# A change to a kernel

A Trainium2 kernel in Tile. Each change is traced through the code before it is run; then its result is given, and at the end why.

## The inputs

From the reference program:

~~~python
D_MODEL = 1024
BATCH = 1
SEQ = 512
DEPTH = 2
GRID_W = 64
CTX_LEN = 256
EPS = 1e-6
ROPE_BASE = 10000.0
ATTN_BLOCK = 128
A_HEADS = 4
A_DK = 128
A_DV = 128
A_WIDTH = A_HEADS * A_DK
HGRN_CHUNK = 16
B_HEADS = 4
B_HALF = 64
B_DV = 2 * B_HALF
B_WIDTH = B_HEADS * B_DV
EVEN_IN = 5 * A_WIDTH + 3 * B_WIDTH
C_HEADS = 16
C_KV_HEADS = 4
C_HEAD_DIM = 64
C_WINDOW = 128
ODD_IN = (C_HEADS + 2 * C_KV_HEADS) * C_HEAD_DIM
N_EXPERTS = 16
N_GROUPS = 4
EXPERTS_PER_GROUP = N_EXPERTS // N_GROUPS
TOP_K = 2
D_EXPERT = 1024
MOE_BLOCK = 128
N_EVEN = (DEPTH + 1) // 2
N_ODD = DEPTH // 2
kernel_name = 'hybrid_hgrn2_diffattn_swa_groupmoe_dit'
F32 = jnp.float32
_drawn_inputs = setup_inputs
def setup_inputs(seed: int = 0) -> dict:
    key = jax.random.key(seed)
    ks = jax.random.split(key, 24)
    d = D_MODEL
    nrm = jax.random.normal
    return {
        'x': nrm(ks[0], (BATCH, SEQ, d), F32),
        'c': nrm(ks[1], (BATCH, d), F32),
        'ctx': nrm(ks[2], (BATCH, CTX_LEN, d), F32),
        'c_ctx': nrm(ks[3], (d,), F32),
        'ada_w': nrm(ks[4], (DEPTH, d, 6 * d), F32) * (0.5 * d ** -0.5),
        'ada_b': nrm(ks[5], (DEPTH, 6 * d), F32) * 0.02,
        'norm_mix_g': 1.0 + 0.02 * nrm(ks[6], (DEPTH, d), F32),
        'norm_ffn_g': 1.0 + 0.02 * nrm(ks[7], (DEPTH, d), F32),
        'even_w_in': nrm(ks[8], (N_EVEN, d, EVEN_IN), F32) * d ** -0.5,
        'even_w_out': nrm(ks[9], (N_EVEN, A_WIDTH + B_WIDTH, d), F32) * (A_WIDTH + B_WIDTH) ** -0.5,
        'hgrn_lb_logits': 0.1 * nrm(ks[10], (DEPTH + 1, 2, A_WIDTH), F32),
        'hgrn_onorm_g': 1.0 + 0.02 * nrm(ks[11], (N_EVEN, A_DV), F32),
        'diff_lambda': 0.1 * nrm(ks[12], (N_EVEN, 4, B_HALF), F32),
        'diff_subln_g': 1.0 + 0.02 * nrm(ks[13], (N_EVEN, B_DV), F32),
        'odd_w_qkv': nrm(ks[14], (N_ODD, d, ODD_IN), F32) * d ** -0.5,
        'odd_w_out': nrm(ks[15], (N_ODD, C_HEADS * C_HEAD_DIM, d), F32) * (C_HEADS * C_HEAD_DIM) ** -0.5,
        'swa_sink': 0.5 * nrm(ks[16], (N_ODD, C_HEADS), F32),
        'router_w': nrm(ks[17], (d, N_EXPERTS), F32) * d ** -0.5,
        'router_b': 0.01 * nrm(ks[18], (N_EXPERTS,), F32),
        'moe_w_gate': nrm(ks[19], (DEPTH, N_EXPERTS, d, D_EXPERT), F32) * d ** -0.5,
        'moe_w_up': nrm(ks[20], (DEPTH, N_EXPERTS, d, D_EXPERT), F32) * d ** -0.5,
        'moe_w_down': nrm(ks[21], (DEPTH, N_EXPERTS, D_EXPERT, d), F32) * D_EXPERT ** -0.5,
        'final_norm_g': 1.0 + 0.02 * nrm(ks[22], (d,), F32),
    }
def setup_inputs(seed=0):
    import zlib
    import numpy as np
    out = dict(_drawn_inputs(seed))
    spreads = {}
    factors = {'norm_mix_g': 2.731,
     'hgrn_lb_logits': 8.0,
     'hgrn_onorm_g': 3.161,
     'diff_subln_g': 3.577,
     'swa_sink': 64.0,
     'final_norm_g': 8.117}
    for name, (base, spread) in spreads.items():
        noise = np.random.default_rng([zlib.crc32(name.encode()), seed]).standard_normal(out[name].shape)
        drawn = base * np.exp(spread * noise) if base else spread * noise
        out[name] = __import__('jax').numpy.asarray(drawn.astype(out[name].dtype))
    for name, factor in factors.items():
        out[name] = (out[name] * factor).astype(out[name].dtype)
    return out
~~~

## The kernel

This version passes the check below. Parts that the changes do not touch are left out, as marked.

~~~python
from contextlib import ExitStack, nullcontext
import numpy as np
import concourse.bass as bass
import concourse.tile as tile
from concourse import mybir
from concourse.bass import ds
FT = mybir.dt.float32
FR = mybir.dt.float32r
BF = mybir.dt.bfloat16
I32 = mybir.dt.int32
U8 = mybir.dt.uint8
AF = mybir.ActivationFunctionType
OP = mybir.AluOpType
# ... lines 14 to 16 left out
D = 1024
SEQ = 512
CTX = 256
NT = 6
NL = 4
EPS = 1e-6
NE = 16
OVMAX = 12
ROOM = [(5, 1, 3), (2, 4, 1, 3)]
BRIEF = [True, False]
# ... lines 27 to 32 stand in the diff
        ranks = sorted(range(1, 16), key=lambda s: (-sum(sizes[s]), s))
        self.order = [15] + [ranks.index(s) for s in range(1, 16)]
# ... lines 35 to 43 stand in the diff
    Plan([(128,)] * 3 + [(64,), (128,)] * 6 + [(64,)]),
]
def const_arrays():
    c = {}
# ... lines 48 to 86 left out
def body(tc, a):
    nc = tc.nc
    V, S, G, T = nc.vector, nc.scalar, nc.gpsimd, nc.tensor
    off = const_arrays()[2]
    def row_bc(ap, n, offset=0):
        return bass.AP(tensor=ap.tensor, offset=ap.offset + offset, ap=[[0, 128], [1, n]])
    with ExitStack() as top:
        cp = top.enter_context(tc.tile_pool(name="const", bufs=1))
        dp = top.enter_context(tc.tile_pool(name="dram", bufs=1, space=DRAM))
        rawp = top.enter_context(tc.tile_pool(name="raw", bufs=4))
        wp = top.enter_context(tc.tile_pool(name="wp", bufs=4))
        wx = top.enter_context(tc.tile_pool(name="wx", bufs=1))
# ... lines 99 to 107 left out
        zero = cp.tile([128, 8], FT, name="zero")
        V.memset(zero, 0.0)
        nbs = [x.nb for x in PLANS]
        YD = dp.tile([(max(nbs) + OVMAX) * 128, D], FT, name="YD")
# ... lines 112 to 120 left out
        def load_raw(ap, pool=None, eng=nc.sync, order=False):
            shape = list(ap.shape)
            n = int(np.prod(shape[1:]))
            raw = (pool or rawp).tile([128, 2048], FT, name="raw", tag="w" if pool is wx else "raw")
            v = raw[:, :n]
            if len(shape) < 4:
                if len(shape) == 3:
                    v = v.rearrange("p (a b) -> p a b", a=shape[1])
                i = eng.dma_start(v, ap)
                if order or eng is not nc.sync:
                    tc.keep_in_program_order(i)
            else:
                v = v.rearrange("p (a b c) -> p a b c", a=shape[1], b=shape[2])
                for i in range(shape[2]):
                    nc.sync.dma_start(v[:, :, i], ap[:, :, i])
            return v
        newest, after = [None], []
        nsplit, raw_in_wx = [0], [False]
        def split(raw):
            k, n = raw.shape[1], int(np.prod(raw.shape[2:]))
            step = min(k, 1024 // n)
            out = []
            for k0 in range(0, k, step):
                src = raw[:, k0:k0 + step]
                nsplit[0] += 1
                if nsplit[0] % 5 == 0 and not raw_in_wx[0]:
                    t = wx.tile([128, 2048], FR, name="w")
                    parts = [t[:, x:x + step * n] for x in (0, 1024)]
                else:
                    parts = [wp.tile([128, 1024], FR, name=x)[:, :step * n] for x in ("wh", "wl")]
                if len(raw.shape) == 4:
                    v = [x.rearrange("p (k a b) -> p k a b", k=step, a=raw.shape[2]) for x in parts]
                else:
                    v = [x.rearrange("p (k a) -> p k a", k=step) for x in parts]
                S.activation(v[0], src, AF.Copy)
                with tc.issue_after(after[0].ins) if after else nullcontext():
                    newest[0] = V.tensor_sub(v[1], src, v[0].bitcast(FT))
                f = [x.rearrange("p (k a) -> p k a", k=step) for x in parts]
                out += [(f[0][:, i], f[1][:, i]) for i in range(step)]
            return out
        def finish(gen):
            while True:
                try:
                    next(gen)
                except StopIteration as e:
                    return e.value
# ... lines 167 to 170 left out
        def conditioning():
            with tc.tile_pool(name="cnd", bufs=1) as p, tc.tile_pool(name="cndp", bufs=1, space=PSUM) as pp:
# ... lines 173 to 181 left out
        def ada_group(pool, acc, li, grp, burst=2, bufs=2):
# ... lines 183 to 193 left out
            raws = [load_raw(w[:, k:k + 1]) for k in range(min(burst, 4))]
            kb = 7 if li and burst == 2 else 1
            row = pool.tile([128, 512], FT, name="mrow", bufs=bufs)
            for k in range(8):
                if k % burst == 0:
                    ps = acc()
                raw = raws.pop(0)
# ... lines 201 to 207 left out
                ahead = k + min(burst, 4)
# ... lines 209 to 217 left out
            src = row if burst < 8 else ps
# ... lines 219 to 226 left out
        def mod_bc(pool, li, part, v, name, bufs=None):
# ... lines 228 to 243 left out
                pt = pp.tile([128, 512], FT, name="acc").rearrange("p (a b) -> p a b", a=4)
# ... lines 245 to 256 left out
        def ada_first(pool, acc, li, burst=2, bufs=2):
# ... lines 258 to 289 left out
        def doubled(pool, k, n, bufs=None):
# ... lines 291 to 302 left out
        def even_mixer(modT1, streams):
            w_in = a["even_w_in"][0].rearrange("(k p) n -> p k n", p=128)
            with ExitStack() as es:
                hp = es.enter_context(tc.tile_pool(name="eh", bufs=1))
                wc = es.enter_context(tc.tile_pool(name="ec", bufs=2))
# ... lines 308 to 314 left out
                    return pp.tile([128, 512], FT, name="acc")
# ... lines 316 to 592 left out
                def b_at(ex, r, k0, n):
                    at = wk.tile([128, 768], FT, name="at")
# ... lines 595 to 617 left out
                def b_out(xs, x_in, acc, wo):
                    ws = [split(load_raw(w_out[:, 4:8, 512 * c:512 * c + 512])) for c in range(2)]
                    yrs = {}
                    def load(t):
                        if t < NT:
                            yrs[t] = wo.tile([128, 512], FT, name="yr")
                            S.dma_start(yrs[t], YC[128 * t:128 * t + 128, 512:])
                            x_in(t)
# ... lines 626 to 645 left out
                with tc.tile_pool(name="eb", bufs=2, reuse_waits="tile") as wk:
                    vts, qTs, kTs, parts, ys = {}, {}, {}, {}, {}
                    last = 4 * NT
                    def proj(j):
# ... lines 650 to 662 left out
                        parts[j] = b_parts(ps, vts[h], t)
                    def turn(j):
                        h, t = divmod(j, NT)
                        if j >= last:
                            return
                        if t == 0:
                            qTs[h] = wk.tile([128, 2, 768], FR, name="qT")
                            kTs[h] = wk.tile([128, 2, 2, 768], FR, name="kT")
                        b_turn(parts.pop(j), qTs[h], kTs[h], t)
# ... lines 672 to 678 stand in the diff
                            G.dma_start(YD[128 * b:128 * b + 128, :], YD[128 * clear[0]:128 * clear[0] + 128, :])
                    proj(0)
                    for j in range(1, NT + 1):
                        proj(j)
                        turn(j - 1)
                    gen = a_proj(0, None, wk, True)
                    def ada_early():
                        for grp in (1, 2):
                            yield from ada_group(wk, acc, 0, grp, bufs=1)
                        modT1.append((yield from ada_first(wk, acc, 1, bufs=1)))
                    ada = ada_early()
                    nxt = b_scores(qTs[0], kTs[0], 0)
                    for j in range(last):
                        h, t = divmod(j, NT)
                        if t == 0:
                            ys[h] = wc.tile([128, NT, 128], FT, name="ya", bufs=1)
                        at = b_at(*nxt)
# ... lines 696 to 720 left out
                with tc.tile_pool(name="ea", bufs=2, reuse_waits="tile") as wk:
# ... lines 722 to 730 left out
                    for h in range(4):
                        cur, nxt = nxt, []
                        if h < 3:
                            y = wc.tile([128, NT, 128], FT, name="ya", bufs=1)
                            gen = a_proj(h + 1, nxt, wk)
                        else:
                            h0.release()
                            xs, x_in = streams()
                            wo = tc.alloc_tile_pool(name="wo", bufs=2, side="right")
                            y = wo.tile([128, NT, 128], FT, name="y3", bufs=1)
                            gen = b_out(xs, x_in, acc, wo)
# ... lines 742 to 797 left out
        def odd_mixer(xs, raws, combine, modT, yT_pool):
            w = a["odd_w_qkv"][0].rearrange("(k p) n -> p k n", p=128)
            with ExitStack() as es:
# ... lines 801 to 811 left out
                    ps = pp.tile([128, 512], FT, name="acc")
# ... lines 813 to 816 left out
                def load(c, eng=nc.sync):
                    return [load_raw(w[:, 4 * kh:4 * kh + 4, 512 * c:512 * c + 512], eng=eng) for kh in range(2)]
                def parts(raws):
                    return [x for raw in raws for x in split(raw)]
# ... lines 821 to 825 left out
                        pt = pp.tile([128, 512], FT, name="acc")
# ... lines 827 to 832 left out
                    pt = pp.tile([128, 512], FT, name="acc")
# ... lines 834 to 837 left out
                with tc.tile_pool(name="qpp", bufs=4, space=PSUM) as pp:
                    with tc.tile_pool(name="qc", bufs=2) as wk:
# ... lines 840 to 859 left out
                    qp_ = es.enter_context(tc.tile_pool(name="qq", bufs=1))
                    qq = qp_.tile([128, NL, 1024], FT, name="qq")
                    with tc.tile_pool(name="qr", bufs=2) as wk:
# ... lines 863 to 880 left out
                    return pp.tile([128, 512], FT, name="acc")
# ... lines 882 to 884 left out
                def scores(u, i):
                    G, t = divmod(u, NL)
                    h = 4 * G + i
                    b0, b1 = span(u)
                    nb = b1 - b0 + 1
# ... lines 890 to 939 left out
                for u in range(4 * NL):
                    G, t = divmod(u, NL)
                    b0, b1 = span(u)
                    blocks = [4, 5] + list(range(b0, b1 + 1))
# ... lines 944 to 947 left out
                    for j in range(nk + 2):
                        if j < nk:
# ... lines 950 to 952 left out
                            at = wk.tile([128, 512], FT, name="at", bufs=4)
# ... lines 954 to 960 left out
                        if j < 4 and u + 1 < 4 * NL:
                            scores(u + 1, j)
                        b = j - 2
                        if b >= 0:
                            for i in range(2):
                                T.matmul(po[64 * i:64 * i + 64], vt[:, blocks[b], 64 * G:64 * G + 64],
                                         ats[b].rearrange("p (j i q) -> p j i q", j=2, i=2)[:, :, i], start=b == 0,
                                         stop=b == nk - 1, tile_position=(0, 64 * i))
                    next(ada, None)
                    V.tensor_mul(yT[:, 2 * G:2 * G + 2, 128 * t:128 * t + 128], po, rb.rearrange("p (j q) -> p j q", j=2))
                    soft.pop(u)
                    if t in (1, 2) and G < 3:
# ... lines 973 to 984 stand in the diff
                G.indirect_dma_start(out=y, out_offset=None, in_=YD[:, :], compute_op=OP.add if c or one else OP.bypass,
                                     in_offset=bass.IndirectOffsetOnAxis(ap=ix[c][:, t:t + 1], axis=0))
            def spread(o, cols):
# ... lines 988 to 993 left out
            def gates():
                if one:
                    g2.append(keep.tile([128, D], FT, name="g210", tag="xh0"))
                    spread(g2[0], gcol[:, :8])
                    return
                for v in range(2):
                    g2.append(keep.tile([128, D], FT, name=f"g2{li}{v}", tag=("xh0", "xl0")[v]))
                    S.dma_start(g2[v], row_bc(MOD[li], D, v * 6 * D + 5 * D))
            wg, wu, wd = (a[n][li] for n in ("moe_w_gate", "moe_w_up", "moe_w_down"))
            H = dp.tile([nt * 128, D], FT, name=f"H{li}")
            sh = [128, nt, 16]
            dsi = [keep.tile([128, nt], I32, name=f"dsi{li}{c}") for c in range(2)]
            dse = [keep.tile([128, nt], I32, name=f"dse{li}{c}") for c in range(2)]
            raw_in_wx[0] = True
            with ExitStack() as es:
                kp = es.enter_context(tc.tile_pool(name=f"mk_{li}", bufs=1))
                psum = es.enter_context(tc.tile_pool(name=f"mps{li}", bufs=6, space=PSUM))
                def tp(shape):
                    return psum.tile(shape, FT, name="tp", bufs=2)
                def acc():
                    return psum.tile([128, 512], FT, name="acc")
                NBT = NB + OVMAX
                if one:
                    gcol = kp.tile([128, 16], FT, name="gcol")
                esi = kp.tile([128, 16], I32, name="esi")
                eoi = kp.tile([128, 16], I32, name="eoi")
# ... lines 1020 to 1028 stand in the diff
                    i = G.indirect_dma_start(out=xg[:rows], out_offset=None, in_=H[:, :], in_offset=bass.IndirectOffsetOnAxis(ap=ix, axis=0))
                    if not in_loop:
                        tc.keep_in_program_order(i)
# ... lines 1032 to 1041 stand in the diff
                    v = src.rearrange("p (u x j) -> p u j x", x=128, j=2)
                    for i in range(k):
                        T.transpose(pt[:, i], v[:, i // 2, i % 2], ident[:m, :m])
                    return pt
                def parts(pt, oh, ol):
                    S.activation(oh, pt, AF.Copy)
                    V.tensor_sub(ol, pt, oh.bitcast(FT))
# ... lines 1049 to 1060 stand in the diff
                        late.setdefault((step, pe), []).append(fn)
                    def do(step, pe):
                        for fn in late.pop((step, pe), []):
                            fn()
                    def gather(p, first, step):
                        b, m = p["b"], p["m"]
                        def get():
# ... lines 1068 to 1075 stand in the diff
                            p["ix"] = (rowi if m == 128 else again[m][:, 0])[:, b:b + 1]
                            p["xg"] = fetch(rowi[:m, b:b + 1], p["n"] % 2 == 0, m)
                        def turn(q):
# ... lines 1079 to 1085 stand in the diff
                        def store(q):
                            if m < 128:
                                p["x"] = wk2.tile([128, 8, m], FT, name="xn", tag="xh" if one else "xn", bufs=1)
                                halves(p["x"], p["pt"])
                            else:
                                parts(p["pt"], *(p[x][:, 4 * q:4 * q + 4] for x in ("xh", "xl")))
                        at(first, False, get)
                        for q in range(2 if m == 128 else 1):
                            at(step + q, True, lambda q=q: turn(q))
                            at(step + 1 + q, False, lambda q=q: store(q))
                    slots, n = [], 0
# ... lines 1097 to 1103 stand in the diff
                    total = 12 * len(slots)
                    ahead, raws, regs = {}, {}, {}
                    def expert(s):
                        e = experts[s]
                        if callable(e):
                            e = regs[s] = regs[s] if s in regs else e()
                        return e
                    def load(u, eng=nc.sync, order=False):
                        s, q = divmod(u, 12)
# ... lines 1113 to 1123 stand in the diff
                    def unit(u):
                        if u not in raws:
                            raws[u] = ahead.pop(u) if u in ahead else load(u)
                        return raws[u]
                    def weights(i):
                        s, q = divmod(i, 12)
                        m, kh, c = q // 2 % 2, q % 2, q // 4
                        if slots[s][0]["m"] < 128:
                            return [], [unit(i)]
                        if q >= 8:
                            return split(unit(i)), [unit(i)]
                        if in_loop:
                            return split(part(m, kh, c)), []
                        rs = [unit(12 * s + 4 * m + 2 * kh + x) for x in range(2)]
                        return [w for r in rs for w in split(r[:, :, 512 * c:512 * c + 512])], rs
                    def hidden(p, c, step):
                        pg, pu = p["ps"]
                        def vec():
                            if c == 0:
                                p["h"] = [wk.tile([128, 8, 128], FR, name=x, bufs=1) for x in ("hh", "hl")]
                            sg = wk.tile([128, 512], FT, name="sg", bufs=1 if one else 2)
                            S.activation(sg, pg, AF.Silu)
                            V.tensor_mul(sg, sg, pu)
                            p["sg"] = sg
                        def turn():
                            p["pt"] = turned(p["sg"])
                        at(step, False, vec)
                        at(step, True, turn)
                        at(step + 1, False, lambda: parts(p["pt"], *(x[:, 4 * c:4 * c + 4] for x in p["h"])))
                    def hidden_thin(p, step):
                        pg, pu = p["ps"]
                        m = p["m"]
                        def vec():
                            sg = wk.tile([128, 512], FT, name="sg", bufs=1 if one else 2)[:, :8 * m]
                            S.activation(sg, pg[:, :8 * m], AF.Silu)
                            V.tensor_mul(sg, sg, pu[:, :8 * m])
                            p["sg"] = sg
                        def turn():
                            p["pt"] = turned(p["sg"])
                        def store():
                            p["h"] = wk.tile([128, 8, m], FT, name="hn", tag="hh" if one else "hn", bufs=1)
                            halves(p["h"].rearrange("p (r i) t -> p i r t", r=128 // m), p["pt"].rearrange("p i (r t) -> p i r t", t=m))
                        if step is None:
                            vec()
# ... lines 1168 to 1180 left out
                    def pick(p, step):
                        def vec():
                            rf = p["ix"]
                            if p["m"] == 128:
                                rf = wk.tile([128, 1], FT, name="rf", bufs=1)
                                V.tensor_copy(rf, p["ix"])
                            p["P"] = wk.tile([128, 512], FT, name="P", tag="sg", bufs=1 if one else 2)
                            for t in EARLY:
                                V.tensor_scalar(p["P"][:, 128 * t:128 * t + 128], C("iota"), 128.0 * t, rf[:, 0:1], OP.add, OP.is_equal)
# ... lines 1190 to 1195 left out
                    def y_tile():
                        return wk2.tile([128, 8, 128], FT, name="y", bufs=1 if one else 2).rearrange("p a b -> p (a b)")
# ... lines 1198 to 1200 left out
                            V.scalar_tensor_tensor(y[rows, at_], po, p["sw"][rows], g2[0][rows, cs], OP.mult, OP.mult)
# ... lines 1202 to 1216 left out
                    def direct(p, step):
                        def vec():
                            p["y"] = gated(p)
                            if not one:
                                store_rows(p, weighted(p))
                        def add():
                            for t in EARLY:
                                for _, rows, at_, cs in pieces(p):
# ... lines 1225 to 1227 left out
                                    V.tensor_add(xs[t][:, cs], xs[t][:, cs], ps)
                                if one:
                                    finale(t)
                        at(step, False, vec)
                        at(step, True, add)
                    def result(p, step):
# ... lines 1234 to 1239 stand in the diff
                                if in_loop:
                                    gather(p, -lead, -lead + 3)
                                else:
                                    p.update(sw=roww[:, p["b"]:p["b"] + 1], xh=x0[0], xl=x0[1])
                                continue
                            turns.append(12 * s - 5 + 2 * x if one else max(12 * s - 5 + 2 * x, 10))
                            gather(p, turns[-3] + 2 if p["n"] > 2 else 4 if p["n"] == 1 else 9, turns[-1])
                    for step in range(-lead, 0):
                        do(step, False)
                        do(step, True)
                    if not in_loop:
                        for eng, us in zip((nc.sync, G), AHEAD[li]):
                            for u in us:
                                ahead[u] = load(u, eng, True)
                    ws = weights(0)
                    for i in range(total + 2):
# ... lines 1256 to 1258 left out
                        if i < total:
# ... lines 1260 to 1263 left out
                            last = s == len(slots) - 1
# ... lines 1265 to 1270 left out
                            for p in ps_:
                                if p["m"] == 128:
                                    for k, (wh, wl) in enumerate(split_):
                                        if q < 8:
                                            kk = 4 * kh + k
                                            mm3(p["ps"][m], p["xh"][:, kk], p["xl"][:, kk], wh, wl, kk == 0, kk == 7)
# ... lines 1277 to 1281 left out
                                elif not whole or not 4 <= q < 8:
                                    for x, raw in enumerate(as_is):
                                        for j in range(2):
                                            kk = (4 * kh + 2 * x if whole and q < 8 else 2 * (q % 4)) + j
                                            o = p["ps"][(m if whole else q // 4) if q < 8 else 0]
                                            thin(o, (p["x"] if q < 8 else p["h"])[:, kk], raw[:, j], kk == 0, kk == 7)
                            for p in ps_:
                                if p["m"] == 128 and q in (3, 7):
                                    hidden(p, c, i + 1)
                                elif p["m"] < 128 and q == (3 if whole else 7):
                                    if whole:
# ... lines 1293 to 1302 stand in the diff
                with ExitStack() as rs:
                    rp = rs.enter_context(tc.tile_pool(name=f"rt{li}", bufs=1))
                    hs = rs.enter_context(ExitStack())
# ... lines 1306 to 1389 left out
                    for x, bufs in enumerate(ROOM[li]):
                        room.append(tc.alloc_tile_pool(name=f"mr{li}{x}", bufs=bufs, side="right", reuse_waits="tile"))
# ... lines 1392 to 1462 left out
                    ix = kp.tile([128, 1], I32, name="ix0")
# ... lines 1464 to 1475 left out
                    V.tensor_copy(esi, red(tt(es_, inner(e16), OP.mult, q3), OP.add, q2))
                    eq = tt(outer(rank), inner(e16), OP.is_equal, q3)
                    base = red(tt(eq, inner(C(f"base{li}")), OP.mult, q3), OP.add, q2)
                    alloc = red(tt(eq, inner(C(f"alloc{li}")), OP.mult, q3), OP.add, q2)
                    ov = tt(cn, alloc, OP.subtract, q2)
                    top = tt(alloc, base, OP.add, q2)
                    s6 = [128, 16, 6]
                    om = stt(e16[:, None, :6].to_broadcast(s6), 128.0, ov[:, :, None].to_broadcast(s6), OP.mult, OP.is_lt, s6)
                    ovb = red(om, OP.add, q2)
                    ovs = red(tt(inner(ovb), tt(outer(e16), inner(e16), OP.is_gt, q3), OP.mult, q3), OP.add, q2)
                    ove = tt(ovs, ovb, OP.add, q2)
                    V.tensor_copy(nov, ove[:, 15:16])
# ... lines 1488 to 1494 stand in the diff
                    de = tt(de, base[:, None, :].to_broadcast(sh), OP.add)
                    n2 = [128, 2, nt]
                    dst = tl(n2)
                    for c in range(2):
                        red(tt(ohs[c], de, OP.mult), OP.add, [128, nt], dst[:, c])
                        V.tensor_copy(dsi[c], dst[:, c])
                        V.tensor_scalar(dse[c], dst[:, c], float(ZERO), None, OP.min)
# ... lines 1502 to 1512 left out
                    gen = run([(lambda s=s: nc.sync.value_load(esi[0:1, s:s + 1], min_val=0, max_val=15)) if s else 0 for s in range(16)],
# ... lines 1514 to 1523 left out
                    row = stt(red(ge, OP.add, [128, 2 * nt]), -128.0, dv, OP.mult, OP.add, [128, 2 * nt])
# ... lines 1525 to 1527 left out
                    n4 = [128, 2 * nt, NBT, 5]
                    pv = hq.tile(n4, BF, name="pv")
                    V.tensor_tensor(pv, ohb[:, :, :, None].to_broadcast(n4),
                                    val.rearrange("p c t i -> p (c t) i")[:, :, None, :].to_broadcast(n4), OP.mult)
                    tb = tp([128, NBT, 5])
                    for i in range(2 * nt):
                        T.matmul(tb, ohr[:, i], pv[:, i], start=i == 0, stop=i == 2 * nt - 1)
                    tbs = tl([128, NBT, 2])
# ... lines 1536 to 1593 stand in the diff
                    ys[u] = wk.tile([128, D], FT, name="yg", bufs=4)
                for c in range(2):
                    for u in new:
                        fetch_y(u, c, ys[u], dsi)
                if t not in EARLY:
                    V.tensor_mul(ys[t], ys[t], g2[t // NL])
                    V.tensor_add(xs[t], xs[t], ys[t])
# ... lines 1601 to 1612 left out
        xs = [None] * NT
        def streams():
            xp = tc.alloc_tile_pool(name="xs", bufs=1, side="right")
            top.callback(xp.release)
            xcp.append(tc.alloc_tile_pool(name="xc", bufs=1, side="right"))
            for t in range(NT):
                xs[t] = (xp if t < NL else xcp[0]).tile([128, D], FT, name=f"xs{t}")
            return xs, lambda t: S.dma_start(xs[t], x_src(t))
        wo, y3, gains = even_mixer(modT1, streams)
        keep = top.enter_context(tc.tile_pool(name="keep", bufs=1))
        def tiles(t):
            return slice(128 * t, 128 * t + 128)
        def y_of(yT, yp):
            def f(wk, t, q):
                yh, yl = (x[:, 4 * q:4 * q + 4] for x in yp[t])
                if (t, q) not in done:
                    done.append((t, q))
                    src = yT[:, 4 * q:4 * q + 4, tiles(t)]
                    S.activation(yh, src, AF.Copy)
                    V.tensor_sub(yl, src, yh.bitcast(FT))
                return yh, yl
            done = []
            return f
# ... lines 1636 to 1642 stand in the diff
            dump("x2_0", NT)
            xcp[0].release()
            yTp.append(tc.alloc_tile_pool(name="yT", bufs=1, side="right"))
            yTp.append(yTp[0].tile([128, 8, 512], FT, name="yT"))
            return yTp[1]
        odd_mixer(xs, raws, combine0, modT1[0], yT_pool)
        yp = tc.alloc_tile_pool(name="yp", bufs=1, side="right")
        y_get = y_of(yTp[1], [[yp.tile([128, 8, 128], FR, name=f"{x}{t}") for x in ("yTh", "yTl")] for t in range(NL)])
        w1 = a["odd_w_out"][0].rearrange("(k p) n -> p k n", p=128)
        ffn(
            1, NL, xs, keep,
# ... lines 1654 to 1658 left out
def kernel(**inputs):
# ... lines 1660 to 1663 left out
    consts, masks, _ = const_arrays()
# ... lines 1665 to 1673 left out
~~~

## The check

Each version is built for the chip and then run in the instruction-level simulator with its race detector on. The run must end, and the outputs must be finite and agree with the reference within bounds. A version can fail by a data race, a semaphore race, a deadlock, NaN or inf, wrong values, a read of memory that it has not written, or a refusal by the build. The simulator fills memory that was never written with NaN and refuses most reads of bytes that still belong to an earlier tile. Tile gives a tile its slot at its first write; tiles of one tag take their slots in the order in which the code first writes them, while other ready work may be reordered; a deadlock over slots is found when the kernel is built.

## Change 1, to the kernel above

~~~diff
--- before.py
+++ after.py
@@ -27,6 +27,8 @@
 FIRST = ["00009111333112", "009311002222444"]
 ROUND = ["00009111112", "009311002222444"]
 AHEAD = [(range(11), range(11, 12)), (range(12), range(0))]
+LOOP_AFTER = [range(12, 20), range(12, 21)]
+LOOP_POOL = [1, 2]
 class Plan:
     def __init__(self, sizes):
         self.sizes = sizes
@@ -35,9 +37,10 @@
         self.base, self.alloc, self.blocks = np.zeros(16), np.zeros(16), []
         self.nb = 0
         for s in range(16):
-            self.base[self.order[s]] = 128 * self.nb
+            b = self.nb + (OVMAX if s == 15 else 0)
+            self.base[self.order[s]] = 128 * b
             self.alloc[self.order[s]] = sum(sizes[s])
-            self.blocks.append([self.nb + x for x in range(len(sizes[s]))])
+            self.blocks.append([b + x for x in range(len(sizes[s]))])
             self.nb += len(sizes[s])
 PLANS = [
     Plan([(128,)] * 5 + [(128, 32)] + [(128,)] * 2 + [(64,)] + [(128,)] * 2 + [(128, 32)] + [(128,)] * 3 + [(64,)]),
@@ -672,7 +675,7 @@
                     z = wk.tile([128, 768], FT, name="z", tag="at")[:, :256]
                     G.memset(z, 0.0)
                     thin = {b for x in PLANS for bs, ms in zip(x.blocks, x.sizes) for b, m in zip(bs, ms) if m < 128}
-                    clear = sorted(thin | set(range(min(nbs), max(nbs) + OVMAX)))
+                    clear = sorted(thin | set(range(min(nbs) - 1, max(nbs) + OVMAX)))
                     G.dma_start(YD[128 * clear[0]:128 * clear[0] + 128, :].rearrange("p (a b) -> p a b", a=4), z[:, None, :].to_broadcast([128, 4, 256]))
                     def clear_next(n):
                         for b in clear[1 + 2 * n:3 + 2 * n]:
@@ -973,12 +976,12 @@
                         keys(G + 1, t - 1)
                     if u + 2 < 4 * NL:
                         queries(u + 2)
-        def ffn(li, nt, xs, keep, project, after_project, before_loop):
+        def ffn(li, nt, xs, keep, project, after_project, at_end):
             plan = PLANS[li]
             NB = plan.nb
             one = nt <= NL
-            EARLY = range(nt if one else 2)
-            ZERO = (NB - 1) * 128
+            EARLY = range(NL)
+            ZERO = (NB - 1 + OVMAX) * 128
             g2 = []
             ys = {}
             def fetch_y(t, c, y, ix):
@@ -1020,9 +1023,9 @@
                 nov = kp.tile([128, 1], I32, name="nov")
                 rowi = kp.tile([128, NBT], I32, name="rowi")
                 roww = kp.tile([128, NBT], FT, name="roww")
-                tab = kp.tile([128, 2, NB], FT, name="tab")
+                tab = kp.tile([128, 2, NBT], FT, name="tab")
                 sizes = sorted({m for x in plan.sizes for m in x if m < 128})
-                again = {m: kp.tile([128, 2, NB], FT, name=f"again{m}") for m in sizes}
+                again = {m: kp.tile([128, 2, NBT], FT, name=f"again{m}") for m in sizes}
                 x0 = [keep.tile([128, 8, 128], FR, name=x + str(li), tag=x) for x in ("xh0", "xl0")]
                 def fetch(ix, other=False, rows=128):
                     xg = keep.tile([128, D], FT, name=f"xg{li}", tag="xl0") if other else kp.tile([128, D], FT, name="xg")
@@ -1032,10 +1035,8 @@
                     return xg
                 in_loop = False
                 room = [rawp]
-                def unit(ap, u, eng, order):
-                    n = len(FIRST[li])
-                    pool = 0 if in_loop else int(FIRST[li][u] if u < n else ROUND[li][(u - n) % len(ROUND[li])])
-                    return load_raw(ap, wx if pool == 9 else room[1 + one if in_loop else pool], eng, order)
+                def loop_pool():
+                    return room[LOOP_POOL[li]]
                 def turned(src):
                     m, k = src.shape[0], src.shape[1] // 128
                     pt = tp([128, k, m])
@@ -1049,12 +1050,13 @@
                 def halves(dst, src):
                     n = src.shape[1] // 2
                     S.activation(dst[:, :n], src[:, :n], AF.Copy)
-                    V.tensor_copy(dst[:, n:], src[:, n:])
+                    newest[0] = V.tensor_copy(dst[:, n:], src[:, n:])
                 def thin(ps, x, w, start, stop):
                     m = x.shape[1]
                     n = 8 * m
                     for r in range(128 // m):
                         T.matmul(ps[m * r:m * r + m, :n], x, w[:, n * r:n * r + n], start=start, stop=stop, tile_position=(0, m * r))
+                early_units = []
                 def run(experts, blocks, sizes):
                     late = {}
                     def at(step, pe, fn):
@@ -1068,8 +1070,8 @@
                             if in_loop:
                                 p["ix"] = wk.tile([128, 1], I32, name="ix")
                                 p["sw"] = wk.tile([128, 1], FT, name="sw")
-                                V.tensor_copy(p["ix"], rowi[:, ds(b + NB, 1)])
-                                V.tensor_copy(p["sw"], roww[:, ds(b + NB, 1)])
+                                V.tensor_copy(p["ix"], rowi[:, ds(b + NB - 1, 1)])
+                                V.tensor_copy(p["sw"], roww[:, ds(b + NB - 1, 1)])
                                 p["xg"] = fetch(p["ix"][:, 0:1])
                                 return
                             p["sw"] = (roww if m == 128 else again[m][:, 1])[:, b:b + 1]
@@ -1079,7 +1081,10 @@
                             if m < 128:
                                 p["pt"] = turned(p["xg"][:m])
                                 return
-                            if q == 0:
+                            if q == 0 and in_loop:
+                                r = loop_pool().tile([128, 2048], FR, name="raw", tag="raw").rearrange("p (a b c) -> p a b c", a=2, b=8)
+                                p["xh"], p["xl"] = r[:, 0], r[:, 1]
+                            elif q == 0:
                                 for x in ("xh", "xl"):
                                     p[x] = wk2.tile([128, 8, 128], FR, name=x, bufs=1 if one else 2)
                             p["pt"] = turned(p["xg"][:, 512 * q:512 * q + 512])
@@ -1097,7 +1102,7 @@
                     for s in range(len(experts)):
                         slots.append([])
                         for b, m in zip(blocks[s], sizes[s]):
-                            r0 = (b + NB) * 128 if in_loop else b * 128
+                            r0 = (b + NB - 1) * 128 if in_loop else b * 128
                             row = (lambda i, k, r0=r0: ds(r0, 128)) if in_loop else (lambda i, k, r0=r0: slice(r0 + i, r0 + i + k))
                             slots[-1].append(dict(b=b, m=m, n=n, row=row))
                             n += 1
@@ -1113,11 +1118,11 @@
                         w = (wg, wu, wd)[q // 4][ds(expert(s), 1)].rearrange("o (u p j) n -> p (o u) (j n)", p=128, j=2)
                         k = len(FIRST[li])
                         pool = 0 if in_loop else int(FIRST[li][u] if u < k else ROUND[li][(u - k) % len(ROUND[li])])
-                        raw = load_raw(w[:, q % 4], wx if pool == 9 else room[1 + one if in_loop else pool], eng, order)
+                        raw = load_raw(w[:, q % 4], loop_pool() if in_loop else wx if pool == 9 else room[pool], eng, order)
                         return raw.rearrange("p (j n) -> p j n", j=2)
                     def part(m, kh, c):
                         w = (wg, wu)[m][ds(expert(0), 1)].rearrange("o (u p j) n -> p (o u) j n", p=128, j=2)
-                        raw = room[1 + one].tile([128, 2048], FT, name="raw", tag="raw").rearrange("p (k n) -> p k n", k=4)
+                        raw = loop_pool().tile([128, 2048], FT, name="raw", tag="raw").rearrange("p (k n) -> p k n", k=4)
                         for x in range(2):
                             nc.sync.dma_start(raw[:, 2 * x:2 * x + 2], w[:, 2 * kh + x, :, 512 * c:512 * c + 512])
                         return raw
@@ -1234,6 +1239,8 @@
                         at(step, False, lambda: store_rows(p, (gated if one else weighted)(p)))
                     lead = 6
                     turns = [0]
+                    if not in_loop:
+                        early_units.append(lambda us: ahead.update({u: load(u) for u in us}))
                     for s, ps_ in enumerate(slots):
                         for x, p in enumerate(ps_):
                             if p["n"] == 0:
@@ -1293,10 +1300,10 @@
                                         hidden_thin(p, i + 1)
                                     else:
                                         at(i, True, lambda p=p: hidden_thin(p, None))
-                                elif q == 9 and last:
+                                elif q == 9 and last and not in_loop:
                                     pick(p, i + 1)
                                 elif q == 11:
-                                    (direct if last else result)(p, i + 1)
+                                    (direct if last and not in_loop else result)(p, i + 1)
                             ws = nws
                         do(i, True)
                         yield
@@ -1488,7 +1495,7 @@
                     eo = red(tt(inner(ove), outer(e16), OP.is_le, q3), OP.add, q2)
                     V.tensor_scalar(eoi, eo, 15.0, None, OP.min)
                     x1 = tl(q2)
-                    V.tensor_scalar(x1, ovs, 128.0, float(NB * 128), OP.mult, OP.add)
+                    V.tensor_scalar(x1, ovs, 128.0, float((NB - 1) * 128), OP.mult, OP.add)
                     ovo = tt(x1, top, OP.subtract, q2)
                     ge = tt(tt(pos, alloc[:, None, :].to_broadcast(sh), OP.is_ge), ovo[:, None, :].to_broadcast(sh), OP.mult)
                     de = tt(ge, pos, OP.add)
@@ -1536,58 +1543,63 @@
                     V.tensor_copy(tbs, tb[:, :, :2])
                     V.tensor_add(rowi, tbs[:, :, 0], tbs[:, :, 1])
                     V.tensor_reduce(roww, tb[:, :, 2:], AX.X, OP.add)
-                    V.tensor_add(tab[:, 0], tbs[:, :NB, 0], tbs[:, :NB, 1])
-                    V.tensor_copy(tab[:, 1], roww[:, :NB])
+                    V.tensor_copy(tab[:, 0], rowi)
+                    V.tensor_copy(tab[:, 1], roww)
                 wk = es.enter_context(tc.tile_pool(name=f"mw{li}", bufs=2, reuse_waits="tile"))
-                first = 0 if one else 8
-                for _ in range(first):
-                    next(gen)
+                done = 2
+                def steps(to):
+                    nonlocal done
+                    for _ in range(to - done):
+                        next(gen)
+                    done = to
+                if BRIEF[li]:
+                    steps(10)
                 for m in sizes:
                     rep = wk.tile([128, 512], FT, name="rep", tag="sg", bufs=1 if one else 2)[:, :128]
                     V.tensor_copy(rep.rearrange("p (r m) -> p r m", m=m), ident[:, None, :m].to_broadcast([128, 128 // m, m]))
-                    pd = tp([128, 2, NB])
+                    pd = tp([128, 2, NBT])
                     T.matmul(pd, rep, tab, start=True, stop=True)
                     V.tensor_copy(again[m], pd)
                 if BRIEF[li]:
                     room[-1].release()
                 wk2 = es.enter_context(tc.tile_pool(name=f"mv{li}", bufs=1, reuse_waits="tile"))
                 if one:
-                    for _ in range(8):
-                        next(gen)
+                    steps(10)
                     gates()
-                for _ in range(12 * 15 - first - 8 * one):
-                    next(gen)
+                steps(11)
+                early_units[0](LOOP_AFTER[li])
+                steps(12)
+                n_ov = nc.values_load(nov[0:1, 0:1], min_val=0, max_val=OVMAX)
+                in_loop = True
+                with tc.For_i(0, n_ov, 1) as j:
+                    finish(run([lambda: nc.sync.value_load(eoi[0:1, ds(j, 1)], min_val=0, max_val=15)], [[j]], [(128,)]))
+                in_loop = False
+                steps(12 * 15)
                 if not one:
                     gates()
-                for _ in range(4):
-                    next(gen)
+                steps(12 * 15 + 2)
+                tc.keep_in_program_order(G.dma_start(YD[ZERO:ZERO + 1, :].rearrange("o (p x) -> (o p) x", p=128), zero))
+                for c in range(2):
+                    for t in EARLY:
+                        if not one and not c:
+                            ys[t] = wk2.tile([128, 8, 128], FT, name="ye", tag=("xh", "xl")[t % 2], bufs=2).rearrange("p a b -> p (a b)")
+                        fetch_y(t, c, xs[t] if one else ys[t], dse)
                 if one:
                     g2.append(keep.tile([128, D], FT, name="fg", tag="xl0"))
                     spread(g2[1], gcol[:, 8:])
-                tc.keep_in_program_order(G.dma_start(YD[ZERO:ZERO + 1, :].rearrange("o (p x) -> (o p) x", p=128), zero))
-                for c in range(2):
-                    if c and not one:
-                        for _ in range(5):
-                            next(gen)
-                        before_loop()
-                    for t in EARLY:
-                        if not one and not c:
-                            ys[t] = wk2.tile([128, 8, 128], FT, name="ye", tag=("xh", "xl")[t], bufs=1 if one else 2).rearrange("p a b -> p (a b)")
-                        fetch_y(t, c, xs[t] if one else ys[t], dse)
-                if not one:
-                    before_loop()
-                    for t in EARLY:
+                else:
+                    for t in EARLY[2:]:
+                        G.tensor_mul(ys[t], ys[t], g2[0])
+                        G.tensor_add(xs[t], xs[t], ys[t])
+                    steps(12 * 15 + 9)
+                    at_end()
+                    at_end()
+                    for t in EARLY[:2]:
                         with tc.issue_after(newest[0].ins):
                             V.tensor_mul(ys[t], ys[t], g2[0])
+                            V.tensor_add(xs[t], xs[t], ys[t])
                 finish(gen)
-                if not one:
-                    for t in EARLY:
-                        V.tensor_add(xs[t], xs[t], ys[t])
-                n_ov = nc.values_load(nov[0:1, 0:1], min_val=0, max_val=OVMAX)
-                in_loop = True
                 raw_in_wx[0] = False
-                with tc.For_i(0, n_ov, 1) as j:
-                    finish(run([lambda: nc.sync.value_load(eoi[0:1, ds(j, 1)], min_val=0, max_val=15)], [[j]], [(128,)]))
             def combine(t, wk):
                 new = [u for u in range(t, min(t + 4, nt)) if u not in ys and u not in EARLY]
                 for u in new:
@@ -1636,7 +1648,7 @@
         wq = a["odd_w_qkv"][0].rearrange("(k p) n -> p k n", p=128)
         raws = []
         def qkv_ahead():
-            raws.append(load_raw(wq[:, 4 * len(raws):4 * len(raws) + 4, 1024:], eng=G))
+            raws.append(load_raw(wq[:, 4 * len(raws):4 * len(raws) + 4, 1024:]))
         combine0 = ffn(0, NT, xs, keep, lambda acc, wk: a_out(wo, y3, gains[:, 0:1], xs, acc, wk),
                        lambda: (dump("x1_0", NT), wo.release()), qkv_ahead)
         def yT_pool():
~~~

### Trace

1. Hunks in order.
- `LOOP_AFTER`, `LOOP_POOL`: units loaded just before the overflow loop, and the pool whose tag "raw" the loop uses.
- `Plan`: slot 15's block moves to NB-1+12.
- `clear`: its range starts at `min(nbs) - 1`.
- `ffn`: `EARLY = range(NL)`, `ZERO = (NB - 1 + OVMAX) * 128`.
- `tab`, `again`: width NB to NBT.
- `loop_pool` replaces an older `unit(ap, ...)`; `halves` sets `newest`; `early_units` is new.
- `get`: loop index `b + NB - 1`; `turn`: loop xh/xl come from one raw tile; `r0`, `load` and `part` follow.
- `pick` and `direct` only outside the loop.
- `x1`: overflow base (NB-1)*128.
- Tail: `For_i` moves from after `finish(gen)` to after `steps(12)`, in the middle of the static generator.
- `qkv_ahead`: queue G becomes sync.

2. Block layout. Slot 15 starts with nb = NB-1, so b = NB-1+12 = NB+11, the last of NBT = NB+12 columns. Overflow block j sits at NB-1+j, and j = 11 gives NB+10. The two ranges are disjoint. `x1`, `r0` and both `ds(b + NB - 1, 1)` use the same base. `ZERO` is the first row of block NB+11. `tab` and `again` have NBT columns, so slot 15 can index them. `YD` has max(nbs)+12 blocks, which contains NB+11. The layout closes.

3. Which generator steps precede the loop? `done = 2`, then `steps(12)`. The two earlier `next(gen)` calls would stand in left-out lines. With them i = 0..11 have run. Without them ten calls would have run i = 0..9. Both include i = 9.

4. Raw slots, li=0. `FIRST[0]` is "00009111333112"; ROUND starts at u=14. `range(12, 20)` gives u=12 pool 1, 13 pool 2, 14..17 pool 0, 18 wx, 19 pool 1. Units 12..19 are read again for c=1 at steps 16..19, so they stay live over the loop. `ROOM[0]` gives pool 1 five slots; 12 and 19 hold two and three remain. The loop takes one for xh/xl and has two for `part` and `load`. Each of those is split into wp tiles and freed. No cycle.

5. Raw slots, li=1. `FIRST[1]` gives units 8..11 to pool 2 (four slots), 12..14 to pool 4, then ROUND: 15 and 16 pool 0, 17 wx, 18 pool 3, 19 and 20 pool 1. Pool 2 holds none of 12..20, and units 8..11 are consumed by i=11. Four slots are free. wx is held by 17, and `raw_in_wx[0]` stays True until after `finish(gen)`, so `split` in the loop stays out of wx.

6. Weights over the loop. `weights(12)` may already be split: two wh and two wl of the four slots each. A loop `part` is [128, 4, 512], step = 2, so two wh and two wl. Two slots of each remain, enough for one unit at a time, since the matmuls of the current unit do not depend on the next one.

7. PSUM. "tp" has two banks and "acc" six. For li=0, slot 1 turns at 10 and 11, and the second half is stored at step 12, so one tp bank is held over the loop. The loop's turns each finish in a store before the next, and one bank serves them. Expert 0's two down accumulators wait for `result(p, 12)`; four acc banks remain for pg, pu and the loop's own down pair in turn. This closes.

8. Gathered rows, the tag "xg". The line is `xg = keep.tile(..., tag="xl0") if other else kp.tile([128, D], FT, name="xg")`, and kp has `bufs=1`. So odd n share one slot, and the loop's `fetch(p["ix"][:, 0:1])` has `other=False` and wants the same slot. Is it free at the loop?
For li=0, `turns` starts [0]; s=1 appends max(7, 10) = 10, s=2 appends 19, s=3 appends 31. n=1 gathers at 4 and is last read by the turn at 11. n=3 gathers at `turns[-3] + 2` = 12, after the loop. n=2 gathers at 9 but goes to xl0, whose earlier tile was last read at i=7. For li=0 the slot is free.

9. The same for li=1. nt = 4, so `one` is True and the append is `12 * s - 5 + 2 * x` with no lower bound. s=1 appends 7, s=2 appends 19, s=3 appends 31. Every slot of the second plan has one block, so n = s.
- n=1: get at 4, turns at 7 and 8. The slot frees after 8.
- n=2: get at 9, n even, tag xl0.
- n=3: `turns` is [0, 7, 19, 31], `turns[-3]` = 7, so `gather(p, 9, 31)`.
Slot 3 is `(64,)`, so `p["xg"] = fetch(rowi[:m, b:b + 1], p["n"] % 2 == 0, m)` with m = 64 and `other` False: a kp "xg" tile written at step 9. Its only reader is `p["pt"] = turned(p["xg"][:m])` at step 31.

10. Can anything release it earlier? For m < 128 there is one turn, `at(step + q, True, ...)` with q = 0, so step 31. `steps(12)` stops at i = 11 at most. Step 31 is emitted by `steps(12 * 15)`, after the `For_i` block. Before the change the loop stood after `finish(gen)`, when every static xg had been transposed.

11. Inside the li=1 loop, `get` runs at -lead = -6 and writes a new kp "xg" tile. Tile must give it the only slot, held by n=3's tile until the transpose of step 31. That transpose follows the loop in the program, and the loop body cannot finish before its gather. Running the transpose before the loop is no way out: `turned` first writes a "tp" tile for it, and tiles of one tag take their slots in the order in which the code first writes them, so it comes behind the loop's own "tp" tiles. The loop's gather waits on the release, and the release waits on the loop: a cycle, independent of the value of `n_ov`, since the body is built whatever the count.

12. Remaining places. `G.tensor_mul` and `G.tensor_add` use ys, g2 and xs, all SBUF, which the Trainium skill allows for GpSimd (it bars only PSUM). The `ye` tiles use tags xh and xl with `bufs=2`, two per tag for four t. The moved `qkv_ahead` only changes the queue. Both `at_end()` calls come before `finish(gen)`, and `combine` skips `EARLY`, which the tail adds. `clear` from `min(nbs) - 1` covers the first overflow block. None of these fails earlier than the slot cycle.

13. Weighing. The layout, raw slots, weight slots and PSUM close. The one fault is the single "xg" slot in ffn 1: a tile written at step 9 and read at step 31 spans a loop whose body needs that slot. It holds on every schedule and is met when the kernel is built. The forecast is a deadlock over slots.

Verdict before the run: it deadlocks (chance of passing: 9 in 100).

### Result

The version deadlocked.

~~~text
DeadlockException: Deadlock detected!
Tile xg0_7745 (needed by I-7748, InstDMACopy from kernel.py::1032) is waiting for a slot of tag 'xl0' of pool 'keep' (bufs=1); all of that tag's slots are held by xg0_7026.
Tile raw_7171 (needed by I-7151, BassTileLoopBlock from kernel.py::1574) is waiting for a slot of tag 'raw' (without tag= or offset=, a tile's tag is its name) of pool 'mr00' (bufs=5); only 2 of that tag's slots are held (by raw_7094, raw_7108), but this control-flow block can't start until as many are free as its body uses.
If the tiles on a line above must be live at the same time, raise bufs= for their tag or give some of them another tag.
  line 1682, in kernel: with tile.TileContext(nc) as tc:
~~~

## Trying a fix

The second message line names the loop block: mr00 has five raw slots, raw_7094 and raw_7108 hold two, and the block needs more than the other three free. These are likely units 12 and 19, placed in pool 1, which `LOOP_AFTER` loads early and steps 12 to 19 read. xg0_7745 behind xg0_7026 in xl0 is later work stuck behind the loop. Step 4 wrongly counted two loop slots beside xh/xl. A repair must clear the loop's tags: unit 12 takes wx, 18 and 19 load afterwards. The same slip likely threatens wh/wl (`weights(12)`) and acc (expert 0's result at 12), so the split waits and step 12's vector work is flushed. In ffn 1, n=3's xg spans steps 9 to 31; its gather moves to 13.

~~~diff
--- before.py
+++ after.py
@@ -25,8 +25,8 @@
 ROOM = [(5, 1, 3), (2, 4, 1, 3)]
 BRIEF = [True, False]
-FIRST = ["00009111333112", "009311002222444"]
+FIRST = ["0000911133319200001111112", "009311002222444"]
 ROUND = ["00009111112", "009311002222444"]
 AHEAD = [(range(11), range(11, 12)), (range(12), range(0))]
-LOOP_AFTER = [range(12, 20), range(12, 21)]
+LOOP_AFTER = [range(12, 18), range(12, 21)]
 LOOP_POOL = [1, 2]
 class Plan:
@@ -1109,4 +1109,5 @@
                     total = 12 * len(slots)
                     ahead, raws, regs = {}, {}, {}
+                    held = [] if in_loop else [12]
                     def expert(s):
                         e = experts[s]
@@ -1132,4 +1133,7 @@
                         return raws[u]
                     def weights(i):
+                        if i in held:
+                            held.clear()
+                            return None
                         s, q = divmod(i, 12)
                         m, kh, c = q // 2 % 2, q % 2, q // 4
@@ -1251,5 +1255,5 @@
                                 continue
                             turns.append(12 * s - 5 + 2 * x if one else max(12 * s - 5 + 2 * x, 10))
-                            gather(p, turns[-3] + 2 if p["n"] > 2 else 4 if p["n"] == 1 else 9, turns[-1])
+                            gather(p, max(turns[-3] + 2, 13) if p["n"] > 2 else 4 if p["n"] == 1 else 9, turns[-1])
                     for step in range(-lead, 0):
                         do(step, False)
@@ -1307,5 +1311,9 @@
                             ws = nws
                         do(i, True)
+                        if i == 11:
+                            do(12, False)
                         yield
+                        if ws is None and i + 1 < total:
+                            ws = weights(i + 1)
                 with ExitStack() as rs:
                     rp = rs.enter_context(tc.tile_pool(name=f"rt{li}", bufs=1))
~~~

Units 12 to 17 then lie in wx, mr01 and rawp, so all five mr00 slots are free at the loop; units 18 to 23 share them afterwards, and 23 can follow 18 after step 19. From unit 25 the rotation is unchanged. No split weights, accumulators or n=3 rows cross the loop. The main risks are the left-out use of `nws`, which must accept None, and a further tag held over the loop. Chance of passing: 66 in 100.

The patched version passed the check.

The run confirms the patch for the check; no chip ran it. It cures the slot fault and keeps the loop mid-stream, giving up early loads of units 18 and 19 and the split of `weights(12)` across the loop. The moved units, the deferred split, the flush at step 11 and the gather at 13 were not tested apart from each other, so some of them may add needless order. The deferred split also rests on left-out lines about `nws`.

## Why change 1 failed

The message gives the rule that decides: a Tile control-flow block starts only when as many slots of a tag are free as its body uses. In ffn 0, units 12 and 19 are the only ones that are loaded into pool 1 before the block and read after it, so they are the two holders that the message counts. Before the change the `For_i` stood after `finish(gen)`, where every static weight load had been read, so the whole pool was free for the loop.

On a chip. The build stops while the instructions are being ordered, so no program exists and nothing reaches a chip.

The trace in hindsight. The forecast was right, but by another cause: steps 9 to 11 put the cycle in ffn 1 on kp's "xg", while the message stops in ffn 0 on the raw slots.

Step 4 is false in "No cycle": two held and three free of five is correct, but three do not suffice for the block. Step 13 is therefore false where it lists the raw slots among what closes, and in "The one fault is the single "xg" slot in ffn 1".

Steps 6 and 7 rest on the same guess, that a body needs only its live peak. Neither the message nor the passing run tests them. Step 3 leaned on left-out lines without effect.

Step 12 is false in "only changes the queue": without `eng=G`, `load_raw` no longer calls `tc.keep_in_program_order(i)` for these loads. The deadlock does not turn on it.

The ffn 1 fault (gather at 9, turn at 31) was not run alone. The patched version lacks it: that gather is at 13, after `steps(12)`.

To carry over. Where a Tile control-flow block stands amid other work, list for each tag in which its body writes new tiles the tiles live across it, and require as many free slots as those new tiles use, not merely enough for one tile at a time.
